# A change to a kernel

A Trainium2 kernel in raw Bass for eight cores. Each change is traced through the code before it is run; then its result is given, and at the end why.

## The inputs

From the reference program:

~~~python
D_MODEL = 2048
BATCH = 1
SEQ = 512
DEPTH = 1
CHUNK = 64
Q_BLOCK = 128
HEAD_DIM = 128
N_HEADS = D_MODEL // HEAD_DIM
A_HEADS = N_HEADS // 4
A_SUB = HEAD_DIM // 2
B_HEADS = N_HEADS // 2
B_KV_HEADS = B_HEADS // 4
WINDOW = 128
W_CHUNKS = WINDOW // CHUNK
C_HEADS = N_HEADS - A_HEADS - B_HEADS
IDX_HEADS = 8
IDX_DIM = 64
TOPK_MAX = 256
NUM_BUCKETS = 32
MAX_DISTANCE = 128
D_FF = 5632
CONV_W = 3
EPS = 1e-6
A_Q = A_HEADS * 2 * A_SUB
A_V = A_HEADS * HEAD_DIM
B_Q = B_HEADS * HEAD_DIM
B_KV = B_KV_HEADS * HEAD_DIM
C_Q = C_HEADS * HEAD_DIM
C_KV = HEAD_DIM
C_IQ = IDX_HEADS * IDX_DIM
IN_SIZES = (A_Q, A_Q, A_V, B_Q, B_KV, B_KV, C_Q, C_KV, C_KV, C_IQ, IDX_DIM, IDX_HEADS)
SPLIT_POINTS = tuple(int(s) for s in np.cumsum(IN_SIZES)[:-1])
D_IN = int(sum(IN_SIZES))
kernel_name = 'hybrid_parallel_heads_chunk_causal_encoder'
_drawn_inputs = setup_inputs
def setup_inputs(seed: int = 0) -> dict:
    key = jax.random.key(seed)
    ks = jax.random.split(key, 24)
    def nrm(k, shape, s):
        return jax.random.normal(k, shape, jnp.float32) * s
    def gain(k, shape):
        return 1.0 + 0.05 * jax.random.normal(k, shape, jnp.float32)
    return {
        'x': nrm(ks[0], (BATCH, SEQ, D_MODEL), 1.0),
        'rel_bias': nrm(ks[1], (NUM_BUCKETS, N_HEADS), 0.3),
        'norm1_g': gain(ks[2], (DEPTH, D_MODEL)),
        'w_in': nrm(ks[3], (DEPTH, D_MODEL, D_IN), D_MODEL ** -0.5),
        'a_q_norm': gain(ks[4], (DEPTH, A_SUB)),
        'a_k_norm': gain(ks[5], (DEPTH, A_SUB)),
        'a_lambda_q1': nrm(ks[6], (DEPTH, A_SUB), 0.1),
        'a_lambda_k1': nrm(ks[7], (DEPTH, A_SUB), 0.1),
        'a_lambda_q2': nrm(ks[8], (DEPTH, A_SUB), 0.1),
        'a_lambda_k2': nrm(ks[9], (DEPTH, A_SUB), 0.1),
        'a_subln': gain(ks[10], (DEPTH, HEAD_DIM)),
        'b_q_norm': gain(ks[11], (DEPTH, HEAD_DIM)),
        'b_k_norm': gain(ks[12], (DEPTH, HEAD_DIM)),
        'b_sinks': nrm(ks[13], (DEPTH, B_HEADS), 0.5),
        'c_q_norm': gain(ks[14], (DEPTH, HEAD_DIM)),
        'c_k_norm': gain(ks[15], (DEPTH, HEAD_DIM)),
        'w_out': nrm(ks[16], (DEPTH, D_MODEL, D_MODEL), D_MODEL ** -0.5),
        'norm2_g': gain(ks[17], (DEPTH, D_MODEL)),
        'w_up': nrm(ks[18], (DEPTH, D_MODEL, 2 * D_FF), D_MODEL ** -0.5),
        'conv_w': nrm(ks[19], (DEPTH, CONV_W, D_FF), CONV_W ** -0.5),
        'conv_b': nrm(ks[20], (DEPTH, D_FF), 0.02),
        'w_down': nrm(ks[21], (DEPTH, D_FF, D_MODEL), D_FF ** -0.5),
    }
def setup_inputs(seed=0):
    import zlib
    import numpy as np
    out = dict(_drawn_inputs(seed))
    spreads = {}
    factors = {'a_q_norm': 2.92,
     'a_lambda_q1': 157.688,
     'a_lambda_k2': 135.146,
     'b_q_norm': 8.0,
     'b_k_norm': 8.0,
     'b_sinks': 8.0,
     'c_q_norm': 8.0,
     'c_k_norm': 8.0,
     'conv_b': 5.46,
     'a_subln': 3.111,
     'a_lambda_k1': 5.055}
    for name, (base, spread) in spreads.items():
        noise = np.random.default_rng([zlib.crc32(name.encode()), seed]).standard_normal(out[name].shape)
        drawn = base * np.exp(spread * noise) if base else spread * noise
        out[name] = __import__('jax').numpy.asarray(drawn.astype(out[name].dtype))
    for name, factor in factors.items():
        out[name] = (out[name] * factor).astype(out[name].dtype)
    return out
~~~

## The kernel

This version passes the check below. Parts that the changes do not touch are left out, as marked.

~~~python
import math
import numpy as np
import concourse.bass as bass
from concourse import mybir
F32 = mybir.dt.float32
F32R = mybir.dt.float32r
ALU = mybir.AluOpType
ACT = mybir.ActivationFunctionType
AX = mybir.AxisListType
CORES = 8
P = 128
SEQ, D = 512, 2048
CHUNK = 64
HD = 128
A_SUB = HD // 2
IDX_HEADS, IDX_DIM = 8, 64
TOPK = 128
BUCKETS = 32
D_FF = 5632
# ... lines 20 to 24 left out
OWN = SEQ // CORES
ROWS = OWN + CONV_W - 1
TT = SEQ // P
KT = D // P
BLK = 512
COLS = D // BLK
HEADS = D // HD
SUPER = D_FF // BLK
FT = D_FF // P
BIAS_SPAN = 640
B_KEYS = 256
B_SLOT = SEQ - B_KEYS
MAX_DISTANCE = 128
FAR = (SEQ - ROWS + 1 - MAX_DISTANCE) // 4 * 4
B_NEAR = SEQ - 3 * CHUNK
W_IN_BLOCKS = [
# ... lines 41 to 50 left out
BLOCK = {name: b for b, (name, _, _) in enumerate(W_IN_BLOCKS)}
NORMS = {"ckv": (1, 128), "ak": (8, 64), "bkv": (2, 128), "aq": (8, 64), "cq": (4, 128), "bq0": (4, 128), "bq1": (4, 128)}
G1, G2, PA_Q, PA_K, PB_Q, PB_K, PC_Q, PC_K, PA_SUB, N_PARAMS = 0, 16, 32, 33, 34, 35, 36, 37, 38, 39
# ... lines 54 to 58 left out
OUT_TILES = [(g[0] + 2 * j, c) for g in GROUPS[:2] for c in range(COLS) for j in range(2)]
OUT_COLS_AT = len(OUT_TILES)
OUT_TILES += [(g[0] + 2 * j, c) for c in range(COLS) for g in GROUPS[2:] for j in range(2)]
OUT_COL_TILES = (len(OUT_TILES) - OUT_COLS_AT) // COLS
PAIRS = KT // 2
IN_TILES = PAIRS * len(W_IN_BLOCKS)
CKV_FIRST = 2
IN_ORDER = [(BLOCK["ckv"], j) for j in range(CKV_FIRST)]
for j in range(PAIRS):
    IN_ORDER += [(BLOCK["iq"], j)] + [(BLOCK["ckv"], j + CKV_FIRST)] * (j + CKV_FIRST < PAIRS)
for name in ("ak", "av", "aq", "bkv", "cq", "bq0", "bq1"):
    IN_ORDER += [(BLOCK[name], j) for j in range(PAIRS)]
TILE_NO = {(W_IN_BLOCKS[b][0], j): i for i, (b, j) in enumerate(IN_ORDER)}
LAST_OF = {b: TILE_NO[name, PAIRS - 1] for name, b in BLOCK.items()}
# ... lines 73 to 78 stand in the diff
UP_AT = OUT_AT + len(OUT_TILES)
DOWN_AT = UP_AT + 2 * PAIRS * SUPER
DOWN_PAIRS = FT // 2
TILES = DOWN_AT + COLS * DOWN_PAIRS
OUT_PARTS = [(c, slice(c * BLK, (c + 1) * BLK)) for c in range(COLS - 1)]
OUT_PARTS += [(COLS - 1, slice(n, n + BLK // 2)) for n in (D - BLK, D - BLK // 2)]
HI_RING = 5
AHEAD = HI_RING - 1
SOFT_RING, PT_RING, OT_RING = 4, 2, 3
SQ_RING = 8
# ... lines 89 to 96 stand in the diff
    return sum(n for _, n in W_IN_BLOCKS[IN_ORDER[i][0]][1]) if i < IN_TILES else BLK
def parts_of(i):
    return 4 if i < IN_TILES and W_IN_BLOCKS[IN_ORDER[i][0]][2] else 2
def program_steps():
# ... lines 101 to 104 left out
    for part, at in enumerate((1.25, 3, 6.75, 10)):
# ... lines 106 to 109 left out
    for name, norm, root, scale, turn, apart in (("ckv", 16.25, 17, 17.75, 19, 0.25), ("ak", 24, 25, 26, 28, 0.25), ("bkv", 48, 49.5, 52.5, 56, 0.5)):
# ... lines 111 to 125 left out
    for h in range(IDX_HEADS):
        put(19.25 + 0.5 * h, ("index", h))
    for r in range(TOPK // 8):
# ... lines 129 to 135 stand in the diff
    slots = [50, 52, 54, 56, 57.75, 59, 60.25, 64, 65.5, 67, 68.5, 70, 71.25, 72.75, 74, 75.25, 76.5, 78.75, 79.75, 80.75, 81.75, 82.75,
             83.75, 84.75]
    in_slot = GROUPS[0] + [None] * 3 + GROUPS[1] + [None] * 2 + HEAD_ORDER[8:] + [None] * 3
    in_slot = [HEAD_ORDER.index(f) if f is not None else None for f in in_slot]
    for s, at in enumerate(slots):
# ... lines 141 to 154 left out
    for c in range(COLS):
        at = OUT_AT + OUT_COLS_AT + OUT_COL_TILES * (c + 1)
# ... lines 157 to 167 left out
    for s in range(SUPER):
        at = UP_AT + 2 * PAIRS * (s + 1)
# ... lines 170 to 174 left out
    for n, (c, _) in enumerate(OUT_PARTS):
        at = DOWN_AT + DOWN_PAIRS * (c + 1)
# ... lines 177 to 210 left out
def shared_uses(steps):
    uses, former, at = {}, {}, 0
    banks = [4, 5, 6]
    one = {"ss", "rstd1q", "iw", "kturn", "ikturn", "qturn", "index", "turn", "values", "mix", "oturn", "xturn", "hturn", "hsum", "dup", "gturn", "uturn", "dfold"}
    for s in steps:
# ... lines 216 to 218 left out
        for part in range(need):
            b = banks[at % len(banks)]
            uses.setdefault(s, []).append((b, former.get(b), at + 1))
# ... lines 222 to 228 stand in the diff
    assert uses[("ss",)][0][1] is None
    nth, seen = {}, {}
    for s in steps:
# ... lines 232 to 239 left out
    for b in EVAC_ORDER:
        tiles = W_IN_BLOCKS[b][2]
# ... lines 242 to 244 left out
    for _, _, tiles in W_IN_BLOCKS:
# ... lines 246 to 251 left out
    at = (nc.sbuf_base + 63) // 64 * 64
# ... lines 253 to 258 left out
    def tensor(name, shape, dt, offset):
        return nc.alloc_sbuf_tensor_at(name, [P, *shape], dt, offset=offset)
    TILE = 2 * BLK * 4
    acts_at = place(2 * KT * SEQ * 4)
    hi_at = place(HI_RING * TILE)
    KEYS_SIZE = 26624
    keys_at = place(KEYS_SIZE)
    EARLY_SIZE = (TT * BLK + 2 * SEQ) * 4
    early_at = place(EARLY_SIZE)
    rows_at = place((HEADS + PT_RING * 4) * ROWS * 4 + SEQ * 4)
    natq_at = place(BLK * 4)
    late_at = place(2 * OT_RING * 4 * ROWS * 4)
# ... lines 271 to 278 left out
    par = tensor("par", [N_PARAMS], F32, place(N_PARAMS * 4))
    kmask_at = place(SEQ * 4)
    kmask_ac = tensor("kmask_ac", [SEQ], F32, kmask_at)
# ... lines 282 to 287 left out
    sink_exp, inv_sum, sinks, neg_sinks = column("sink_exp", 8), column("inv_sum", 8), column("sinks", 8), column("neg_sinks", 8)
    ratio = column("ratio", 8)
    far_bias = column("far_bias", HEADS)
    lam_sum, lam_exp, neg_lam = column("lam_sum", 2), column("lam_exp", 2), column("neg_lam", 2)
    ss2, ss2_sum, rstd2, flag = column("ss2", 4), column("ss2_sum", 1), column("rstd2", 1), column("flag", 1)
    rstd2g, rstd2_dup, halo_ss = column("rstd2g", 1), column("rstd2_dup", 1), column("halo_ss", 1)
# ... lines 294 to 329 stand in the diff
    MIX = 2 * 4 * ROWS * 4
    mixed = [tensor(f"mixed{n}", [2, 4, ROWS], F32, a) for n, a in enumerate((late_at + KT * ROWS * 4, pT_at))]
    assert 2 * OT_RING * 4 * ROWS * 4 >= KT * ROWS * 4 + MIX and PT_RING * 4 * ROWS * 4 >= MIX
# ... lines 333 to 345 left out
    x_sq = tensor("x_sq", [SQ_RING, TT, P], F32, keys_at)
# ... lines 347 to 350 left out
    x2T = tensor("x2T", [KT, ROWS], F32, X2_AT)
# ... lines 352 to 359 left out
    xq_own = tensor("xq_own", [KT, ROWS], F32, late_at)
# ... lines 361 to 364 left out
    g_nat = tensor("g_nat", [BLK], F32, late_at)
    d_nat = tensor("d_nat", [2, BLK], F32, late_at)
    u_nat = tensor("u_nat", [BLK], F32, late_at + 2048)
# ... lines 368 to 385 stand in the diff
    bias_dram = nc.dram_tensor("bias_dram", (HEADS, BIAS_SPAN), F32, kind="Internal").ap()
    def sem(name):
        return nc.alloc_semaphore(name)
    x_in = [sem(f"x_in{j}") for j in range(PAIRS)]
    x_second_in, last_half_in = sem("x_second_in"), sem("last_half_in")
    raw_in = {a: sem(f"raw_in{n}") for n, a in enumerate(used)}
# ... lines 392 to 397 left out
    x_hi_ready, x_ready, x_squared, sq_summed, ss_rows_ready = (sem("x_hi_ready"), sem("x_ready"), sem("x_squared"), sem("sq_summed"),
# ... lines 399 to 402 left out
    hi_ready, lo_ready, pair_done, in_full, in_evac, shared_full = (sem("hi_ready"), sem("lo_ready"), sem("pair_done"), sem("in_full"),
# ... lines 404 to 412 left out
    xq_ready, pad_ready, own_copied, rows_evac = sem("xq_ready"), sem("pad_ready"), sem("own_copied"), sem("rows_evac")
# ... lines 414 to 435 left out
    def wide(ap):
        return ap.bitcast(F32)
# ... lines 438 to 448 left out
        return nat[:, step[2], 0:g * w], (g, w), k_ss[:, step[2] * g:(step[2] + 1) * g]
    def every_head(rows, heads, size):
# ... lines 451 to 457 stand in the diff
    LAST_K_NORM = ("knorm", BLOCK["bkv"], TT - 1)
    def squares_of(step):
        return squares_first if norm_no[step] <= norm_no[LAST_K_NORM] else squares_then
    norm_no = {s: n for n, s in enumerate(s for s in steps if s[0] in ("knorm", "qnorm", "onorm"))}
    def tiles_evacuated(b, n=None):
        tiles = W_IN_BLOCKS[b][2]
        return evacs_before[b] + (n + 1 if n is not None else len(tiles) if tiles else 1)
    block = nc.Block()
    block.__enter__()
# ... lines 467 to 496 stand in the diff
                sp.dma_start(sinks[:], sinks_in).then_inc(lam_loaded, 16)
# ... lines 498 to 505 stand in the diff
        sp.wait_ge(stored, 16 * len(OUT_PARTS))
    @block.gpsimd
    def _(pool):
        pool.dma_start(hot[0:BUCKETS, :], one_hot).then_inc(table_loaded, 16)
        pool.dma_start(table[0:BUCKETS, :], rel_bias).then_inc(table_loaded, 16)
# ... lines 511 to 533 left out
        def inverse_root(out_ap, sums, n, ready):
            rows, cols = sums.shape
            first = OWN if sums.shape[0] == HALO else 0
# ... lines 537 to 539 left out
            nc.gpsimd.tensor_tensor(out_ap, scratch, minus_half[first:first + rows, 0:cols], ALU.pow).then_inc(ready, 1)
# ... lines 541 to 544 left out
        for step in steps:
# ... lines 546 to 552 left out
            elif kind == "kroot":
                b = step[1]
                tiles = W_IN_BLOCKS[b][2]
                g, w = NORMS[W_IN_BLOCKS[b][0]]
                pool.wait_ge(squares_used, norm_no[("knorm", b, tiles[-1])] + 1)
# ... lines 558 to 567 left out
            elif kind == "bias_load":
                dst, f0, heads, s0, near, _, logits_done = bias_tables[step[1]]
                pool.wait_ge(bias_stored, 16)
# ... lines 571 to 577 stand in the diff
                pool.wait_ge(selected, 1)
                pool.wait_ge(masks_loaded, 48)
                linked(nc.gpsimd.tensor_tensor(selection[0:ROWS, :], selection[0:ROWS, :], kmask_ac[0:ROWS, :], ALU.add))
# ... lines 581 to 598 left out
            elif kind == "resid":
                pool.wait_ge(pair_done, SOFT_END)
                pool.dma_start(resid[0:OWN, :], xq[0:OWN, :]).then_inc(resid_loaded, 16)
                pool.wait_ge(q_turned, len(q_norms))
                for c in range(COLS):
                    pool.dma_start(x_halo[HALO * c:HALO * (c + 1), :], xq[OWN:, c * BLK:(c + 1) * BLK]).then_inc(halo_loaded, 16)
                pool.dma_start(conv_par[:], conv_in).then_inc(conv_loaded, 16)
# ... lines 606 to 611 left out
            elif kind == "pad":
                pool.wait_ge(pair_done, KEYS_END)
                nc.gpsimd.memset(oT_pad[:], 0.0).then_inc(pad_ready, 1)
    @block.scalar
    def _(act):
        def copy(dst, src, ready=None, scale=1.0):
            ins = nc.scalar.activation(dst, src, ACT.Copy, scale=scale)
            if ready is not None:
                ins.then_inc(ready, 1)
        for step in steps:
# ... lines 622 to 624 left out
            if kind == "xsplit":
                k = step[1]
                j = k // 2
# ... lines 628 to 640 stand in the diff
            elif kind == "ss":
                act.wait_ge(sq_summed, KT // COL_GROUPS)
                copy(ss_rows[:], bank[uses[("ss",)][0][0]][:], ss_rows_ready)
# ... lines 644 to 646 left out
            elif kind == "evac":
                b = step[1]
                name, _, tiles = W_IN_BLOCKS[b]
                last = LAST_OF[b] + 1
                if name in ROW_BLOCKS:
                    act.wait_ge(q_turned, q_norms.index(b))
                    act.wait_ge(pair_done, last)
                    copy(natq[0:OWN, :], bank[ROW_BLOCKS[name][0]][0:OWN, :], own_copied)
                    continue
                if tiles is None:
                    act.wait_ge(pair_done, last)
# ... lines 658 to 667 left out
                for m, t in enumerate(tiles):
                    if m < len(tiles) - 1:
                        act.wait_ge(in_full, full_before[b] + m + 1)
                    else:
                        act.wait_ge(pair_done, last)
# ... lines 673 to 686 left out
            elif kind in ("knorm", "qnorm", "onorm"):
# ... lines 688 to 690 left out
                else:
                    name, _, tiles = W_IN_BLOCKS[step[1]]
                    if name in ROW_BLOCKS:
                        act.wait_ge(rows_evac, list(ROW_BLOCKS).index(name) + 1)
                    else:
                        act.wait_ge(in_evac, tiles_evacuated(step[1], tiles.index(step[2]) if tiles else None))
# ... lines 697 to 779 left out
            elif kind == "gevac":
                s = step[1]
                act.wait_ge(pair_done, UP_AT + 2 * PAIRS * (s + 1))
# ... lines 783 to 796 left out
            elif kind == "gelu":
                act.wait_ge(conv_ready, n)
                nc.scalar.activation(gelu_g[:], conv[:], ACT.Gelu).then_inc(gelu_ready, 1)
            elif kind == "uevac":
                s = step[1]
                act.wait_ge(pair_done, UP_AT + 2 * PAIRS * s + PAIRS)
# ... lines 803 to 807 left out
            elif kind == "devac":
                c = step[1]
                act.wait_ge(pair_done, DOWN_AT + DOWN_PAIRS * (c + 1))
# ... lines 811 to 817 left out
    def _(dve):
# ... lines 819 to 826 left out
        for step in steps:
# ... lines 828 to 830 left out
            if kind == "xsplit":
                k = step[1]
                dve.wait_ge(x_hi_ready, k + 1)
# ... lines 834 to 840 stand in the diff
                dve.wait_ge(hi_ready, i + 1)
                slot, m = slot_of[i], width(i)
                v.tensor_tensor(w_lo[slot][:, :, 0:m], w_raw[slot][:, :, 0:m], wide(w_hi[:, i % HI_RING, :, 0:m]),
                                ALU.subtract).then_inc(lo_ready, 1)
# ... lines 845 to 851 stand in the diff
                edge = natq[OWN:ROWS, :]
                dve.wait_ge(q_turned, q_norms.index(step[1]))
                dve.wait_ge(pair_done, LAST_OF[step[1]] + 1)
                linked(v.tensor_copy(edge, halo[0:HALO, :]))
                dve.wait_ge(own_copied, list(ROW_BLOCKS).index(name) + 1)
                linked(v.tensor_tensor(natq[0:OWN, :], own[OWN:, :], natq[0:OWN, :], ALU.add))
                settle()
                for g in range(1, COL_GROUPS):
                    first = P // COL_GROUPS * g
# ... lines 861 to 869 left out
            elif kind == "lam":
                for col, scale in ((PA_Q, -A_SUB ** -0.5), (PB_Q, -HD ** -0.5), (PC_Q, -HD ** -0.5)):
                    v.tensor_scalar(par[:, col:col + 1], par[:, col:col + 1], scale, None, ALU.mult)
                v.tensor_scalar(par[:, PA_SUB:PA_SUB + 1], par[:, PA_SUB:PA_SUB + 1], 1.0 - LAM_INIT, None, ALU.mult).then_inc(par_ready, 1)
# ... lines 874 to 883 left out
            elif kind == "ss":
                dve.wait_ge(shared_full, shared_value)
                v.tensor_copy(ss_x[:], bank[shared][:, 0:TT]).then_inc(ss_taken, 1)
# ... lines 887 to 892 left out
            elif kind in ("knorm", "qnorm", "onorm"):
                src, (g, w), sums = norm_source(step)
                dve.wait_ge(squares_ready, norm_no[step] + 1)
                v.tensor_reduce(sums, squares_of(step)[0:src.shape[0], 0:g * w].rearrange("p (g w) -> p g w", g=g), AX.X,
                                ALU.add).then_inc(squares_used, 1)
            elif kind == "kscale":
                _, b, t = step
                g, w = NORMS[W_IN_BLOCKS[b][0]]
                dve.wait_ge(k_rstd_ready, k_norms.index(b) + 1)
# ... lines 902 to 909 left out
            elif kind == "iqturn":
                for part, (b, _, _) in enumerate(uses[step]):
                    dve.wait_ge(iq_hi_ready, part + 1)
                    lo = iq_stack[IDX_DIM:, 4 * part:4 * part + 4, :]
                    v.tensor_tensor(lo, heads4(b)[IDX_DIM:], wide(lo), ALU.subtract).then_inc(iq_ready, 1)
# ... lines 915 to 940 left out
            elif kind == "scores":
# ... lines 942 to 944 left out
                if grp == "b":
                    keys, biases, first = B_KEYS, bias_b[(f - 4) // 4][0:ROWS, f % 4, :], neg_sinks[0:ROWS, f - 4:f - 3]
# ... lines 947 to 994 left out
            elif kind == "ohalo":
# ... lines 996 to 998 left out
                for g in range(COL_GROUPS):
                    first = P // COL_GROUPS * g
# ... lines 1001 to 1014 left out
            elif kind == "xgain":
# ... lines 1016 to 1018 left out
                own = bank[x_bank][:, 0:4 * OWN].rearrange("p (j r) -> p j r", j=4)
                v.tensor_tensor(x2T[:, 4 * c:4 * c + 4, 0:OWN], own, over(par[:, G2 + 4 * c:G2 + 4 * c + 4], 4, OWN), ALU.mult).then_inc(x2_ready, 1)
            elif kind == "root2":
                dve.wait_ge(resid_squared, COLS)
                v.tensor_reduce(ss2_sum[0:OWN, :], ss2[0:OWN, :], AX.X, ALU.add).then_inc(ss2_summed, 1)
# ... lines 1024 to 1055 left out
            elif kind == "dfold":
                dve.wait_ge(shared_full, shared_value)
                cols = resid[0:OWN, OUT_PARTS[step[1]][1]]
                v.tensor_tensor(cols, bank[shared][0:OWN, 0:cols.shape[1]], cols, ALU.add).then_inc(out_ready, 1)
    @block.tensor
    def _(pe):
# ... lines 1062 to 1065 left out
        def three(o, l_hi, l_lo, r_hi, r_lo, start, stop):
            nc.tensor.matmul(o, l_hi, r_hi, start=start, stop=False)
            nc.tensor.matmul(o, l_hi, r_lo, start=False, stop=False)
            return nc.tensor.matmul(o, l_lo, r_hi, start=False, stop=stop)
        def loaded(i, part):
# ... lines 1071 to 1077 stand in the diff
                ins = nc.tensor.matmul(bank[b][OWN * k:OWN * (k + 1), :], lhs(k), w_raw[slot_of[i]][:, k, :], start=first, stop=last)
            ins.then_inc(pair_done, 1)
        def own_rows(i, b, first, last, own_of):
            loaded(i, 0)
            for k in range(2):
                ins = nc.tensor.matmul(bank[b][OWN * k:OWN * (k + 1), :], own_of(k), w_raw[slot_of[i]][:, k, :], start=first, stop=last)
            return ins
        def halo_rows(i, b, first, last, halo_of):
            for n in range(2):
                for k in range(2):
                    stationary = halo_of(n, k)
                    at = P // COL_GROUPS * (2 * n + k)
                    ins = nc.tensor.matmul(bank[b][at:at + stationary.shape[-1], :], stationary, w_raw[slot_of[i - 1 + n]][:, k, :], start=first, stop=last)
                ins.then_inc(pair_done, 1)
        def rows_pair(i, part, product, b, first, last, emptied_by):
            k = part
            if part == 0:
                pe.wait_ge(lo_ready, i + 1)
                if first:
# ... lines 1097 to 1099 left out
            if part == 1:
                ins.then_inc(pair_done, 1)
        def mm(i, part):
            if i < IN_TILES:
                b, j = IN_ORDER[i]
                name, _, tiles = W_IN_BLOCKS[b]
                if name in ROW_BLOCKS:
                    if part == 0:
                        banks = ROW_BLOCKS[name]
                        if j == 0:
                            pe.wait_ge(xq_ready, 1)
# ... lines 1111 to 1113 left out
                        own_rows(i, banks[0], j == 0, j == PAIRS - 1, lambda k: xq_own[:, 2 * j + k, 0:OWN])
                        if j % 2:
                            halo_rows(i, banks[1], j == 1, j == PAIRS - 1, lambda n, k: xq_own[:, 2 * (j - 1 + n) + k, OWN:])
# ... lines 1117 to 1124 stand in the diff
                    pe.wait_ge(lo_ready, i + 1)
                if b == 0 and part % 2 == 0:
                    pe.wait_ge(x_ready, 2 * j + 2 if part or j == PAIRS - 1 else 2 * j + 1)
                last, m = j == PAIRS - 1, width(i)
                order = [(t, k) for t in tiles for k in range(2)] if last else [(t, k) for k in range(2) for t in tiles]
                for t, k in order[part * len(order) // 4:(part + 1) * len(order) // 4]:
# ... lines 1131 to 1137 stand in the diff
                if part == 3:
                    ins.then_inc(pair_done, 1)
            elif i < UP_AT:
# ... lines 1141 to 1156 left out
            elif i < DOWN_AT:
                s, n = divmod(i - UP_AT, 2 * PAIRS)
                half, j = divmod(n, PAIRS)
# ... lines 1160 to 1164 left out
                if half == 1:
                    b = GATE_BANKS[s % 2]
                    if part == 0:
                        loaded(i, 0)
                        if j == 0:
                            fresh(b)
                            acc_emptied[b] = (g_evac, s + 1)
                    ins = nc.tensor.matmul(bank[b][0:ROWS, :], x2T[:, 2 * j + part, :], w_raw[slot_of[i]][:, part, :],
                                           start=j == 0 and part == 0, stop=j == PAIRS - 1 and part == 1)
                    if part == 1:
                        ins.then_inc(pair_done, 1)
                elif part == 0:
                    b = UP_BANKS[s % 2]
                    if j == 0:
# ... lines 1179 to 1190 left out
        def transpose_rows(b, src, n, rows=ROWS):
# ... lines 1192 to 1195 left out
        for step in steps:
# ... lines 1197 to 1214 left out
            elif kind == "sumsq":
                part = step[1]
                pe.wait_ge(x_squared, COL_GROUPS * (part + 1))
# ... lines 1218 to 1228 left out
            elif kind == "rstd1q":
                pe.wait_ge(rstd1_ready, 1)
                nc.tensor.matmul(bank[shared][0:ROWS, 0:1], ident[:, P - ROWS:], rstd1[:, TT - 1:TT], start=True, stop=True).then_inc(shared_full, 1)
            elif kind == "iw":
                pe.wait_ge(in_evac, TT)
                nc.tensor.matmul(bank[shared][0:ROWS, 0:IDX_HEADS], reverse[:], nat[:, TT - 1, 256:256 + IDX_HEADS],
                                 start=True, stop=True).then_inc(shared_full, 1)
            elif kind == "kturn":
                _, b, j = step
                tiles = W_IN_BLOCKS[b][2]
# ... lines 1239 to 1250 left out
                pe.wait_ge(in_evac, tiles_evacuated(BLOCK["iq"]))
# ... lines 1252 to 1303 left out
            elif kind == "xturn":
                c = step[1]
                pe.wait_ge(resid_ready, c + 1)
                transpose_rows(shared, resid[:, c * BLK:(c + 1) * BLK], 4, OWN).then_inc(shared_full, 1)
# ... lines 1308 to 1325 left out
            elif kind == "dfold":
                pe.wait_ge(d_evac, n)
                c, cols = OUT_PARTS[step[1]]
                half = d_nat[:, c % 2, cols.start % BLK:(cols.stop - 1) % BLK + 1]
                nc.tensor.matmul(bank[shared][:, 0:half.shape[1]], fold[:], half, start=True, stop=True).then_inc(shared_full, 1)
    block.__exit__(None, None, None)
def masks(core):
    slot = np.arange(SEQ)[None, :]
    row = np.arange(ROWS)[:, None]
    first = OWN * (core + 1) - SEQ
# ... lines 1336 to 1341 left out
def bucket_one_hot():
    rel = np.arange(BIAS_SPAN) - (SEQ - 1)
    half, exact = BUCKETS // 2, BUCKETS // 4
# ... lines 1345 to 1349 left out
def kernel(**inputs):
# ... lines 1351 to 1354 left out
    def tiles(w):
        return w.reshape(-1, 2, P, w.shape[-1]).transpose(0, 2, 1, 3)
    def block_cols(b):
        return np.concatenate([a["w_in"][:, c:c + n] for c, n in W_IN_BLOCKS[b][1]], axis=1)
# ... lines 1359 to 1371 stand in the diff
        "lam": np.broadcast_to(np.stack([a[n] for n in ("a_lambda_q1", "a_lambda_k1", "a_lambda_q2", "a_lambda_k2")]), (P, 4, A_SUB)),
        "sinks": np.broadcast_to(a["b_sinks"], (P, len(a["b_sinks"]))),
        "far_bias": np.broadcast_to(a["rel_bias"][BUCKETS // 2 - 1], (P, HEADS)),
# ... lines 1375 to 1379 left out
    for core in range(CORES):
# ... lines 1381 to 1383 left out
        own = {
            "xT": keys.T.reshape(PAIRS, 2, P, TT, P).transpose(0, 2, 3, 1, 4),
            "xq": rows,
        }
# ... lines 1388 to 1394 stand in the diff
    trunk_kernel(nc, *args)
    r = run_bass_kernel_spmd(nc, [{f"in_{n}": m[n] for n in names} for m in in_maps], core_ids=list(range(CORES)))
    return np.concatenate([r.results[core]["out"][::-1] for core in range(CORES)]).reshape(1, SEQ, D)
~~~

## The check

Each version is built for the chip and then run in the instruction-level simulator with its race detector on. The run must end, and the outputs must be finite and agree with the reference within bounds. A version can fail by a data race, a semaphore race, a deadlock, NaN or inf, wrong values, a read of memory that it has not written, or a refusal by the build. The simulator fills memory that was never written with NaN and refuses most reads of bytes that still belong to an earlier tile.

## Change 1, to the kernel above

~~~diff
--- before.py
+++ after.py
@@ -73,6 +73,8 @@
 EVAC_ORDER = sorted(LAST_OF, key=LAST_OF.get)
 Q_BANK = {"iq": 7, "aq": 7}
 ROW_BLOCKS = {"cq": (0, 7), "bq0": (1, 2), "bq1": (7, 3)}
+WIDE_BLOCKS = [BLOCK[name] for name in ROW_BLOCKS]
+NARROW = [b for b in range(1, len(W_IN_BLOCKS)) if b not in WIDE_BLOCKS]
 OUT_BANKS, OUT_HALO = (0, 1, 7, 3), 2
 UP_BANKS, GATE_BANKS = (7, 2), (0, 1)
 OUT_AT = IN_TILES
@@ -89,8 +91,10 @@
 COL_GROUPS = 4
 B_HALF_END = TILE_NO["bkv", PAIRS // 2 - 1] + 1
 KEYS_END = LAST_OF[BLOCK["bkv"]] + 1
+WIDE_FROM = KEYS_END
 HALO = ROWS - OWN
 INDEX_END, XQ_BEGIN, A_END, C_END, C_SOFT_END, NAT_END, SOFT_END = 32, 45, 62, 70, 73, 57, 86
+SPARE_END = 70
 def group_of(f):
     return "a" if f < 4 else "b" if f < 12 else "c"
 def width(i):
@@ -129,7 +133,7 @@
         put(23 + 0.5 * r, ("topk", r))
     put(31.5, ("hide",))
     for n, load, parts in ((0, B_HALF_END, (46, 47)), (1, B_HALF_END, (48, 49)), (2, 52.5, (57, 58)), (3, 56.75, (62, 63)),
-                           (4, 66, (71,)), (5, 69.25, (75,))):
+                           (4, 66, (71,)), (5, SPARE_END + 0.25, (75,))):
         put(load, ("bias_load", n))
         for part, at in enumerate(parts):
             put(at, ("bias_mask", n, part))
@@ -222,7 +226,7 @@
             former[b] = (s, part)
             at += 1
     return uses
-def trunk_kernel(nc, xT, xq, w_ckv, w_in, w_out, w_up, w_down, par_in, conv_in, lam_in, sinks_in, far_in, rel_bias, one_hot,
+def trunk_kernel(nc, xT, xq, w_ckv, w_in, w_q, w_out, w_up, w_down, par_in, conv_in, lam_in, sinks_in, far_in, rel_bias, one_hot,
                  mask_ac, row_flag, out):
     steps = program_steps()
     uses = shared_uses(steps)
@@ -294,36 +298,38 @@
     ring = (nc.sbuf_usable_end - at) // TILE
     raw_at = place(ring * TILE)
     QUARTER, LO_AT = KT * P * 4, KT * SEQ * 4
-    acts_hi = tensor("acts_hi", [TT, KT, P], F32R, acts_at)
-    acts_lo = tensor("acts_lo", [TT, KT, P], F32R, acts_at + LO_AT)
-    x_raw = tensor("x_raw", [TT, KT, P], F32, acts_at + LO_AT)
-    halves = [acts_at + q * QUARTER for q in (2, 6)]
+    HALF_K = KT // 2
+    acts_hi = tensor("acts_hi", [2, TT, HALF_K, P], F32R, acts_at)
+    acts_lo = tensor("acts_lo", [2, TT, HALF_K, P], F32R, acts_at + LO_AT)
+    x_raw = tensor("x_raw", [2, TT, HALF_K, P], F32, acts_at + LO_AT)
+    def all_quarters(acts, k, n=1):
+        half, first = divmod(k, HALF_K)
+        return acts[:, half, :, first, :] if n == 1 else acts[:, half, :, first:first + n, :]
+    def quarter(acts, t, k):
+        return acts[:, k // HALF_K, t, k % HALF_K, :]
+    def both_halves(first, then, half):
+        return [acts_at + n * LO_AT + half * LO_AT // 2 + q * QUARTER // 2 for n in range(2) for q in range(first, then)]
+    halves = both_halves(2, 3, 0)
     bias = [tensor(f"bias{n}", [2, SEQ], F32, a) for n, a in enumerate(halves)]
-    bias_b = [tensor(f"bias_b{n}", [4, B_KEYS], F32, a) for n, a in enumerate(halves)]
+    bias_b = [tensor(f"bias_b{n}", [4, B_KEYS], F32, a) for n, a in enumerate((halves[0], raw_at))]
     soft = [tensor(f"soft{n}", [SOFT_RING // 2, SEQ], F32, a + QUARTER // 2) for n, a in enumerate(halves)]
     soft_b = tensor("soft_b", [SOFT_RING, B_KEYS], F32, halves[0] + QUARTER // 2)
     def slots(start, end):
         return [start + n * TILE for n in range((end - start) // TILE)]
     X2_AT = early_at + 4096 - KT * ROWS * 4
     assert X2_AT >= keys_at + 24576 and early_at == keys_at + KEYS_SIZE
-    def half_done(name, quarter_list, half):
-        places = [acts_at + q * QUARTER + half * QUARTER // 2 for q in quarter_list]
-        return TILE_NO[name, PAIRS // 2 * (half + 1) - 1] + 1, [a for p in places for a in slots(p, p + QUARTER // 2)]
-    more_slots = {}
-    for name, quarter_list in (("av", (0, 1, 4, 5)),):
-        for half in range(2):
-            done, places = half_done(name, quarter_list, half)
-            more_slots[done] = more_slots.get(done, []) + places
-    for done, places in ((INDEX_END, slots(early_at + 8192, early_at + EARLY_SIZE)), (A_END, slots(keys_at, keys_at + 16384)),
-                         (NAT_END, slots(early_at + 4096, early_at + 8192)), (C_END, slots(keys_at + 16384, keys_at + 20480)), (C_SOFT_END, slots(halves[1] + QUARTER // 2, halves[1] + QUARTER)),
-                         (SOFT_END, slots(keys_at + 20480, keys_at + 24576) + slots(halves[0], halves[0] + QUARTER) + slots(halves[1], halves[1] + QUARTER // 2)),
-                         (KEYS_END, slots(hi_at + TILE, hi_at + HI_RING * TILE)),
-                         (KEYS_END + 1, [a for q in (3, 7) for a in slots(acts_at + q * QUARTER, acts_at + (q + 1) * QUARTER)]),
-                         (UP_AT, slots(hi_at, hi_at + TILE))):
-        more_slots[done] = more_slots.get(done, []) + places
-    last_use = {a: UP_AT + 16 * 4 * n + 16 for n, a in enumerate(slots(keys_at, keys_at + FT * OWN * 4 + TILE - 1))}
-    early_slots = slots(late_at, late_at + 2 * OT_RING * 4 * ROWS * 4)
-    last_use |= {a: XQ_BEGIN for a in early_slots}
+    late_slot = slots(late_at, late_at + 2 * OT_RING * 4 * ROWS * 4)
+    ring_slots = slots(raw_at, raw_at + ring * TILE)
+    half_ends = [TILE_NO["av", PAIRS // 2 * (half + 1) - 1] + 1 for half in range(2)]
+    gated_from = {keys_at + n * TILE: UP_AT + 16 * 4 * n + 16 for n in range(3)}
+    SPARE = ring_slots[0]
+    wide_places = [(half_ends[half], a, TILES) for half in range(2) for a in both_halves(0, 1, half)]
+    wide_places += [(KEYS_END, hi_at + n * TILE, TILES) for n in (1, 3)]
+    wide_places += [(KEYS_END + 1, a, TILES) for a in both_halves(2, 3, 1)]
+    wide_places += [(A_END, a, min(gated_from.get(b, TILES) for b in (a, a + TILE))) for a in (keys_at, keys_at + 2 * TILE)]
+    wide_places += [(C_SOFT_END, halves[1], TILES), (SOFT_END, halves[0], TILES)]
+    single_places = [(INDEX_END, early_at + 2 * TILE, TILES), (NAT_END, early_at + TILE, TILES), (C_END, keys_at + 4 * TILE, TILES),
+                     (SOFT_END, keys_at + 5 * TILE, TILES), (SOFT_END, SPARE, TILES), (UP_AT, hi_at, TILES)]
     qT = tensor("qT", [HEADS, ROWS], F32, rows_at)
     pT_at = rows_at + HEADS * ROWS * 4
     pT = tensor("pT", [PT_RING, 4, ROWS], F32, pT_at)
@@ -368,18 +374,39 @@
     gelu_g = tensor("gelu_g", [4, OWN], F32, late_at + 4096)
     conv = tensor("conv", [4, OWN], F32, late_at + 4096 + 4 * OWN * 4)
     w_hi = tensor("w_hi", [HI_RING, 2, BLK], F32R, hi_at)
-    free = [(a, 0) for a in early_slots + slots(raw_at, raw_at + ring * TILE)]
-    slot_of, use_of, wait_of, used = [], [], [], {}
-    for i in range(TILES):
-        address, done = free[i]
+    free = [(a, 0) for a in late_slot + ring_slots]
+    slot_of, use_of, wait_of, landing_of, used = [], [], [], [], {}
+    def take(i, address, done, landing):
         slot_of.append(address)
         wait_of.append(done)
-        used[address] = used.get(address, 0) + 1
-        use_of.append(used[address])
-        for more in [address] + more_slots.get(i + 1, []):
-            if len(free) <= last_use.get(more, TILES):
-                free.append((more, i + 1))
+        landing_of.append(landing)
+        used[address] = used.get(address, 0) + (landing == address)
+        use_of.append(used[landing])
+    for i in range(WIDE_FROM):
+        address, done = free[i]
+        take(i, address, done, address)
+        if address not in late_slot or len(free) <= XQ_BEGIN:
+            free.append((address, i + 1))
+    left = {a: done for a, done in free[WIDE_FROM:] if a in ring_slots}
+    wide_places += [(max(left[a], left[a + TILE]), a, TILES) for a in ring_slots[1::2]]
+    single_places.append((left[SPARE], SPARE, SPARE_END))
+    for i in range(WIDE_FROM, TILES, 2):
+        double = min(p for p in wide_places if i + 2 <= p[2])
+        singles = sorted(p for p in single_places if i + 2 <= p[2])[:2]
+        if len(singles) == 2 and singles[1][0] < double[0]:
+            for n, (done, address, end) in enumerate(singles):
+                take(i + n, address, done, address)
+                single_places.remove((done, address, end))
+                single_places.append((i + 2, address, end))
+        else:
+            done, address, end = double
+            apart = i + 2 == TILES
+            for n in range(2):
+                take(i + n, address + n * TILE, done, address + n * TILE * apart)
+            wide_places.remove(double)
+            wide_places.append((i + 2, address, end))
     w_raw = {a: tensor(f"w_raw{n}", [2, BLK], F32, a) for n, a in enumerate(used)}
+    w_two = {a: tensor(f"w_two{n}", [4, BLK], F32, a) for n, a in enumerate(sorted({p[1] for p in wide_places}))}
     split_slots = list(dict.fromkeys(slot_of[:KEYS_END]))
     w_lo = {a: tensor(f"w_lo{n}", [2, BLK], F32R, a) for n, a in enumerate(split_slots)}
     bank = [nc.alloc_psum_tensor(f"bank{b}", [P, BLK], F32) for b in range(8)]
@@ -451,7 +478,7 @@
         return rows.rearrange("p (a s) -> p a s", a=1).to_broadcast([ROWS, heads, size])
     bias_tables = [(bias[n][0:ROWS], 2 * n, 2, 0, FAR, kmask_ac, 0) for n in range(2)]
     bias_tables += [(bias[n][0:ROWS], 12 + 2 * n, 2, 0, FAR, selection, 4 * (n + 1)) for n in range(2)]
-    bias_tables += [(bias_b[n][0:ROWS], 4 + 4 * n, 4, B_SLOT, B_NEAR, kmask_ac, 8 + 2 * (n + 1)) for n in range(2)]
+    bias_tables += [(bias_b[n][0:ROWS], 4 + 4 * n, 4, B_SLOT, B_NEAR, kmask_ac, 10 * (n == 0)) for n in range(2)]
     B_FIRST = soft_no[8]
     def soft_rows(a):
         return soft_b[:, a % SOFT_RING, :] if a >= B_FIRST else soft[a % SOFT_RING // 2][:, a % 2, :]
@@ -467,30 +494,37 @@
     @block.sync
     def _(sp):
         def load_tile(i):
+            b, j = IN_ORDER[i]
             if wait_of[i]:
                 sp.wait_ge(pair_done, wait_of[i])
-            if i < IN_TILES:
-                b, j = IN_ORDER[i]
-                src = w_in[(b - 1) * PAIRS + j] if b else w_ckv[j]
+            sp.dma_start(w_raw[slot_of[i]][:, :, 0:width(i)], w_in[NARROW.index(b) * PAIRS + j] if b else w_ckv[j]).then_inc(raw_in[landing_of[i]], 16)
+        def load_two(i):
+            sp.wait_ge(pair_done, max(wait_of[i:i + 2]))
+            if i < OUT_AT:
+                src = w_q[(i - WIDE_FROM) // 2]
             elif i < UP_AT:
-                src = w_out[i - OUT_AT]
+                src = w_out[(i - OUT_AT) // 2]
             elif i < DOWN_AT:
-                src = w_up[i - UP_AT]
+                src = w_up[(i - UP_AT) // 2]
             else:
-                src = w_down[i - DOWN_AT]
-            if i < TILES - 1:
-                sp.dma_start(w_raw[slot_of[i]][:, :, 0:width(i)], src).then_inc(raw_in[slot_of[i]], 16)
+                src = w_down[(i - DOWN_AT) // 2]
+            if landing_of[i] == landing_of[i + 1]:
+                sp.dma_start(w_two[slot_of[i]][:], src).then_inc(raw_in[landing_of[i]], 16)
+                return
+            sp.dma_start(w_raw[slot_of[i]][:], src[:, 0:2, :]).then_inc(raw_in[landing_of[i]], 16)
+            if i + 2 < TILES:
+                sp.dma_start(w_raw[slot_of[i + 1]][:], src[:, 2:4, :]).then_inc(raw_in[landing_of[i + 1]], 16)
             else:
                 for k in range(2):
-                    sp.dma_start(w_raw[slot_of[i]][:, k, :], src[:, k, :]).then_inc(last_half_in if k else raw_in[slot_of[i]], 16)
-        sp.dma_start(x_raw[:, :, 0, :], xT[0, :, :, 0, :]).then_inc(x_in[0], 16)
+                    sp.dma_start(w_raw[slot_of[i + 1]][:, k, :], src[:, 2 + k, :]).then_inc(last_half_in if k else raw_in[landing_of[i + 1]], 16)
+        sp.dma_start(all_quarters(x_raw, 0), xT[0, :, :, 0, :]).then_inc(x_in[0], 16)
         sp.dma_start(par[:], par_in).then_inc(par_loaded, 16)
         load_tile(0)
-        sp.dma_start(x_raw[:, :, 1, :], xT[0, :, :, 1, :]).then_inc(x_second_in, 16)
+        sp.dma_start(all_quarters(x_raw, 1), xT[0, :, :, 1, :]).then_inc(x_second_in, 16)
         for i in range(1, TILE_NO["iq", PAIRS - 1] + 1):
             b, j = IN_ORDER[i]
             if b == BLOCK["ckv"]:
-                sp.dma_start(x_raw[:, :, 2 * j:2 * j + 2, :], xT[j]).then_inc(x_in[j], 16)
+                sp.dma_start(all_quarters(x_raw, 2 * j, 2), xT[j]).then_inc(x_in[j], 16)
             load_tile(i)
             if i == TILE_NO["iq", 0]:
                 sp.dma_start(lam_rows[:], lam_in).then_inc(lam_loaded, 16)
@@ -498,8 +532,10 @@
         sp.dma_start(kmask_ac[0:ROWS, :], mask_ac).then_inc(masks_loaded, 16)
         sp.dma_start(flag[0:ROWS, :], row_flag).then_inc(masks_loaded, 16)
         sp.dma_start(far_bias[:], far_in).then_inc(masks_loaded, 16)
-        for i in range(TILE_NO["iq", PAIRS - 1] + 1, TILES):
+        for i in range(TILE_NO["iq", PAIRS - 1] + 1, WIDE_FROM):
             load_tile(i)
+        for i in range(WIDE_FROM, TILES, 2):
+            load_two(i)
         for n, (_, cols) in enumerate(OUT_PARTS):
             sp.wait_ge(out_ready, n + 1)
             sp.dma_start(out[:, cols], resid[0:OWN, cols]).then_inc(stored, 16)
@@ -571,7 +607,7 @@
                 if logits_done:
                     pool.wait_ge(logits_ready, logits_done)
                 else:
-                    pool.wait_ge(pair_done, B_HALF_END)
+                    pool.wait_ge(pair_done, SPARE_END if step[1] == 5 else B_HALF_END)
                 src = bass.AP(tensor=bias_dram.tensor, offset=f0 * BIAS_SPAN + near, ap=[[1, ROWS], [BIAS_SPAN, heads], [1, SEQ - near]])
                 pool.dma_start(dst[:, :, near - s0:], src).then_inc(bias_loaded[step[1]], 16)
             elif kind == "hide":
@@ -628,13 +664,13 @@
                 act.wait_ge(x_second_in if k == 1 else x_in[j], 16)
                 if k == 0:
                     act.wait_ge(par_loaded, 16)
-                copy(acts_hi[:, :, k, :], x_raw[:, :, k, :], x_hi_ready, par[:, G1 + k:G1 + k + 1])
+                copy(all_quarters(acts_hi, k), all_quarters(x_raw, k), x_hi_ready, par[:, G1 + k:G1 + k + 1])
                 if k >= SQ_RING:
                     act.wait_ge(sq_summed, (k - SQ_RING) // COL_GROUPS + 1)
-                nc.scalar.activation(x_sq[:, k % SQ_RING], x_raw[:, :, k, :], ACT.Square).then_inc(x_squared, 1)
+                nc.scalar.activation(x_sq[:, k % SQ_RING], all_quarters(x_raw, k), ACT.Square).then_inc(x_squared, 1)
             elif kind == "split":
                 i = step[1]
-                act.wait_ge(raw_in[slot_of[i]], 16 * use_of[i])
+                act.wait_ge(raw_in[landing_of[i]], 16 * use_of[i])
                 if i >= HI_RING:
                     act.wait_ge(pair_done, i - HI_RING + 1)
                 copy(w_hi[:, i % HI_RING, :, 0:width(i)], w_raw[slot_of[i]][:, :, 0:width(i)], hi_ready)
@@ -834,7 +870,7 @@
                 dve.wait_ge(x_squared, k + 1)
                 if k == 0:
                     dve.wait_ge(par_loaded, 16)
-                v.scalar_tensor_tensor(acts_lo[:, :, k, :], x_raw[:, :, k, :], par[:, G1 + k:G1 + k + 1], wide(acts_hi[:, :, k, :]),
+                v.scalar_tensor_tensor(all_quarters(acts_lo, k), all_quarters(x_raw, k), par[:, G1 + k:G1 + k + 1], wide(all_quarters(acts_hi, k)),
                                        ALU.mult, ALU.subtract).then_inc(x_ready, 1)
             elif kind == "split":
                 i = step[1]
@@ -845,7 +881,7 @@
             elif kind == "xq":
                 dve.wait_ge(pair_done, XQ_BEGIN + 1)
                 own = slice(P - ROWS, P)
-                v.tensor_tensor(xq_own[:], wide(acts_hi[:, TT - 1, :, own]), wide(acts_lo[:, TT - 1, :, own]), ALU.add).then_inc(xq_ready, 1)
+                v.tensor_tensor(xq_own.rearrange("p (h k) r -> p h k r", h=2), wide(acts_hi[:, :, TT - 1, :, own]), wide(acts_lo[:, :, TT - 1, :, own]), ALU.add).then_inc(xq_ready, 1)
             elif kind == "evac" and W_IN_BLOCKS[step[1]][0] in ROW_BLOCKS:
                 name = W_IN_BLOCKS[step[1]][0]
                 own, halo = (bank[b] for b in ROW_BLOCKS[name])
@@ -1071,7 +1107,7 @@
             if part and i == TILES - 1:
                 pe.wait_ge(last_half_in, 16)
             elif part == 0:
-                pe.wait_ge(raw_in[slot_of[i]], 16 * use_of[i])
+                pe.wait_ge(raw_in[landing_of[i]], 16 * use_of[i])
         def two_halves(i, b, lhs, first, last):
             for k in range(2):
                 loaded(i, k)
@@ -1117,8 +1153,8 @@
                     return
                 if tiles is None:
                     def product(k, hi, lo, start, stop):
-                        return three(bank[Q_BANK[name]][0:ROWS, :], acts_hi[:, TT - 1, 2 * j + k, P - ROWS:],
-                                     acts_lo[:, TT - 1, 2 * j + k, P - ROWS:], hi, lo, start, stop)
+                        return three(bank[Q_BANK[name]][0:ROWS, :], quarter(acts_hi, TT - 1, 2 * j + k)[:, P - ROWS:],
+                                     quarter(acts_lo, TT - 1, 2 * j + k)[:, P - ROWS:], hi, lo, start, stop)
                     rows_pair(i, part, product, Q_BANK[name], j == 0, j == PAIRS - 1, (in_evac, tiles_evacuated(b)))
                     return
                 if part == 0:
@@ -1131,7 +1167,7 @@
                     if j == 0 and k == 0:
                         fresh(t)
                         acc_emptied[t] = (in_evac, tiles_evacuated(b, tiles.index(t)))
-                    ins = three(bank[t][:, 0:m], acts_hi[:, t, 2 * j + k, :], acts_lo[:, t, 2 * j + k, :], w_hi[:, i % HI_RING, k, 0:m],
+                    ins = three(bank[t][:, 0:m], quarter(acts_hi, t, 2 * j + k), quarter(acts_lo, t, 2 * j + k), w_hi[:, i % HI_RING, k, 0:m],
                                 w_lo[slot_of[i]][:, k, 0:m], j == 0 and k == 0, last and k == 1)
                     if last and k == 1 and t != tiles[-1]:
                         ins.then_inc(in_full, 1)
@@ -1359,13 +1395,16 @@
     w_out = np.stack([tiles(a["w_out"][f * HD:(f + 2) * HD, c * BLK:(c + 1) * BLK])[0] for f, c in OUT_TILES])
     w_up = tiles(a["w_up"]).reshape(PAIRS, P, 2, 2, SUPER, BLK)[:, :, :, ::-1].transpose(4, 3, 0, 1, 2, 5).reshape(-1, P, 2, BLK)
     w_down = tiles(a["w_down"]).reshape(DOWN_PAIRS, P, 2, COLS, BLK).transpose(3, 0, 1, 2, 4).reshape(-1, P, 2, BLK)
+    def two_by_two(w):
+        return w.reshape(-1, 2, P, 2, BLK).transpose(0, 2, 1, 3, 4).reshape(-1, P, 4, BLK)
     def gain(name):
         v = a[name]
         return (np.concatenate([v, v]) if len(v) < P else v).reshape(-1, P).T
     shared = {
         "w_ckv": tiles(block_cols(0)),
-        "w_in": np.concatenate([tiles(block_cols(b)) for b in range(1, len(W_IN_BLOCKS))]),
-        "w_out": w_out, "w_up": w_up, "w_down": w_down,
+        "w_in": np.concatenate([tiles(block_cols(b)) for b in NARROW]),
+        "w_q": two_by_two(np.concatenate([tiles(block_cols(b)) for b in WIDE_BLOCKS])),
+        "w_out": two_by_two(w_out), "w_up": two_by_two(w_up), "w_down": two_by_two(w_down),
         "par": np.concatenate([gain(n) for n in ("norm1_g", "norm2_g", "a_q_norm", "a_k_norm", "b_q_norm", "b_k_norm", "c_q_norm",
                                                  "c_k_norm", "a_subln")], axis=1),
         "conv": np.concatenate([a["conv_w"], a["conv_b"][None]]).reshape(4, FT, P).transpose(2, 1, 0),
@@ -1388,7 +1427,7 @@
         own["mask_ac"], own["row_flag"] = masks(core)
         in_maps.append(shared | {n: np.ascontiguousarray(v) for n, v in own.items()})
     nc = bacc.Bacc("TRN2", target_bir_lowering=False, num_devices=CORES, dynamic_dma_scratch_size=4096)
-    names = ["xT", "xq", "w_ckv", "w_in", "w_out", "w_up", "w_down", "par", "conv", "lam", "sinks", "far_bias", "rel_bias", "one_hot",
+    names = ["xT", "xq", "w_ckv", "w_in", "w_q", "w_out", "w_up", "w_down", "par", "conv", "lam", "sinks", "far_bias", "rel_bias", "one_hot",
              "mask_ac", "row_flag"]
     args = [nc.dram_tensor(f"in_{n}", in_maps[0][n].shape, F32, kind="ExternalInput").ap() for n in names]
     args.append(nc.dram_tensor("out", (OWN, D), F32, kind="ExternalOutput").ap())
~~~

### Trace

1. The hunks, in order.
   - `WIDE_BLOCKS`, `NARROW`, `WIDE_FROM` and `SPARE_END = 70` are new. `bias_load` 5 moves to 70.25.
   - `w_q` is a new argument.
   - `acts_hi`, `acts_lo` and `x_raw` become `[2, TT, HALF_K, P]`. `halves` moves, and `bias_b[1]` goes to `raw_at`.
   - Slot lists become `wide_places` and `single_places`. `landing_of` and `w_two` are new.
   - Table 4 waits for 10 logits; table 5 waits for `pair_done` 70.
   - SP gets `load_two`. ACT and PE wait on `raw_in[landing_of[i]]`.
   - Activation reads go through `all_quarters` and `quarter`; the `xq` operands get one more dim.
   - The host packs weights with `two_by_two`.

2. Numbers. QUARTER is 16·128·4 = 8192, LO_AT is 32768, TILE is 4096. One (half, t) piece holds 8·128·4 = 4096 bytes. Nine blocks of eight pairs give IN_TILES = 72. By `IN_ORDER`: ckv/iq 0–15, ak 16–23, av 24–31, aq 32–39, bkv 40–47, cq 48–55, bq0 56–63, bq1 64–71. So B_HALF_END = 44 and KEYS_END = WIDE_FROM = 48. OUT has 32 tiles, UP_AT = 104, DOWN_AT = 104+176 = 280, TILES = 368. Every boundary from 48 on is even, so no double load straddles two arrays.

3. Does the layout agree everywhere? k=0 gives half 0, first 0; k=7 gives (0,7); k=8 gives (1,0); k=15 gives (1,7). The load of j=3 covers k=6,7, and j=4 covers 8,9, so a pair never crosses a half. Its destination is [P,4,2,128], matching `xT[j]`. `x_raw` and `acts_lo` share one base and shape, so the in-place subtraction stays elementwise. `quarter(...)[:, P - ROWS:]` slices a [P,128] piece to 66 columns. This agrees.

4. Is the new `xq` operand legal? Output is [P,2,8,66], and inputs are [P,2,8,66] with steps 4096, 128, 1. That is three free dims, and the Trainium skill's page on DVE scalar operands gives tensor_tensor three 3-D patterns. h and k in `xq_own` form k=8h+k', the same order `quarter` uses. Legal and in the right order.

5. Are `halves` free in time? `both_halves(2, 3, 0)` gives acts_at+8192 and acts_at+40960. Bias (4096 bytes) covers t=2, half 0; its last reader is bkv pair 3, tile 43, and the load waits for `pair_done` 44. Soft lies on t=3, half 0, which `xq` still reads at `pair_done` 46. Could soft be written before that read? Soft work starts at slot 50, after the cq tiles begin; PE does `pe.wait_ge(xq_ready, 1)` at tile 48, and later PE results that softmax needs follow it. The read is finished.

6. The first wide places. Half 0, t=0,1 is offered at 28 and half 1 at 32, the ends of av's halves. Those are the old quarters 0,1,4,5: eight tiles before, four doubles now. t=2,3 of half 1 is offered at 49. Reaching 49 needs tile 48's matmul, which needs `xq_ready`; bkv finished at 48. Closed by `pe.wait_ge(xq_ready, 1)`.

7. Other places. `w_hi` slots 1..4 are doubles at hi_at+TILE and hi_at+3·TILE from 48, after tile 47, the last split. keys_at and keys_at+8192 come at 62 with ends min(120,184) = 120 and min(248,TILES) = 248. `i + 2 <= p[2]` makes the last use at most tiles 118 and 119, while the gated output of super 0 follows `pair_done` 120. The single tiles at INDEX_END, NAT_END, C_END and SOFT_END keep their old addresses and times, SPARE aside.

8. halves[1] is now offered whole at C_SOFT_END 73, where its bias part formerly waited for 86. Is anyone still reading it? `bias_b[1]` has left it. Table 3 (bias[1]) serves logits 10 and 11, whose soft rows, 10%4//2 = 1 and 11%4//2 = 1, are in soft[1]. Soft[1] was already released at 73, and those rows cannot be consumed before their logits were formed from bias[1]. Closed.

9. SPARE. `bias_b[1]` is 4·256·4 = 4096 bytes, exactly ring slot 0. The early entry ends at 70, so its last tiles are at most 68 and 69. In `halo_rows` the second `ins.then_inc(pair_done, 1)` follows all reads of both tiles, so 70 covers them. Pool waits `SPARE_END if step[1] == 5`. It returns at SOFT_END 86, the release `bias_b[1]` had before. Table 4 keeps `10 * (n == 0)` = 10, and table 5 gets 0 and takes the else branch. The mask step's lines are left out.

10. Landing counts. A double at a: n=0 raises used[a] by one; n=1 adds 0 to used[a+TILE] and appends used[a]. One DMA into `w_two[a]` adds 16, and both tiles wait for 16·used[a]. Ring slot a continues its count from the narrow phase. Can two DMAs be in flight on one semaphore? Reuse is entered as i+2, so `pair_done` has passed both tiles, each of which waited for the full count. The Trainium skill's DMA page asks for the full 16 per in-flight buffer, and this satisfies it.

11. Deadlock by slots? Tiles 48,50 take waits 28; 52,54 take 32 unless ring leftovers come sooner; then 48, 49 and i+2 entries. A middle trip near 100 chooses the smallest done value from more than a dozen doubles, far below i. Two singles are taken only if the second is below the double. SP waits for the max of the two, at most i. No cycle.

12. Does every ring slot stand in `left`? Each has one outstanding entry in the queue, so free[48:] names each once. `ring_slots[1::2]` needs a+TILE to exist, so an odd ring. `ring` depends on omitted placements; no printed line shows it even.

13. Last trip, i=366: `apart` is true and landings differ. Tile 366 loads from src[:, 0:2]; tile 367 loads k=0 on `raw_in` and k=1 on `last_half_in`, matching `loaded`. Tile 366 waits only on `raw_in`. Correct.

14. Host. `two_by_two` yields [n, P, tile, k, BLK] flattened to [P,4,BLK]; rows 0,1 are tile i and rows 2,3 are i+1. cq, bq0 and bq1 are 512 wide, and (i-48)//2 runs 0..11. `NARROW.index(b)` matches the concatenation order. The names and signature both put `w_q` after `w_in`.

15. Forecast: the riskiest new access is `bias_b[1]` in ring slot 0; `pool.wait_ge(pair_done, SPARE_END ...)` with the end of 70 closes it. No fault shows. Ring parity and the hidden mask lines remain the residual risk.

Verdict before the run: it passes the check (chance of passing: 83 in 100).

### Result

The version read memory that it had not written, or went out of bounds.

~~~text
RuntimeError: Attempt to read data for sbuf tensor w_raw20_159 (id: 116) accessed memory that's potentially conflicting with
  - w_two0_188 (line 264, 
~~~

## Trying a fix

The message, cut after `(line 264,`, refuses a read through `w_raw20` of bytes that conflict with `w_two0`; 159, 188 and 116 are its own labels. `w_two0` is the lowest double place, `acts_at`, offered at 28 and taken by tile 48. The narrow phase names one late slot and the ring, likely 19, so index 20 is also `acts_at`. `load_two`, added by the change, writes 16 KiB-per-two-rows packs through `w_two`, while `own_rows` reads through the separately allocated `w_raw[slot_of[i]]`. Waiting is not what fails: the bytes were written under another tensor. Writer and readers need one tensor. Making `w_raw` a view of `w_two` in every double place also covers `halo_rows`, `two_halves`, the up product, narrow ring loads and any left-out reader, which patching each printed read would not.

~~~diff
--- before.py
+++ after.py
@@ -406,6 +406,13 @@
             wide_places.remove(double)
             wide_places.append((i + 2, address, end))
-    w_raw = {a: tensor(f"w_raw{n}", [2, BLK], F32, a) for n, a in enumerate(used)}
     w_two = {a: tensor(f"w_two{n}", [4, BLK], F32, a) for n, a in enumerate(sorted({p[1] for p in wide_places}))}
+    w_raw = {}
+    for n, a in enumerate(used):
+        if a in w_two:
+            w_raw[a] = w_two[a][:, 0:2, :]
+        elif a - TILE in w_two:
+            w_raw[a] = w_two[a - TILE][:, 2:4, :]
+        else:
+            w_raw[a] = tensor(f"w_raw{n}", [2, BLK], F32, a)
     split_slots = list(dict.fromkeys(slot_of[:KEYS_END]))
     w_lo = {a: tensor(f"w_lo{n}", [2, BLK], F32R, a) for n, a in enumerate(split_slots)}
~~~

Both halves of each double are now read under the tensor that the DMA writes, and narrow loads into those ring slots use the same views. The double places are disjoint and no single place lies inside one, so each address has one owner. Addresses, waits and counts stay. The new risk is slicing a view where a whole tensor stood; the printed uses are plain slices. A later fault in the reused places could still have been hidden. Chance of passing: 80 in 100.

The patched version passed the check.

The run confirms that one name for writer and readers satisfies the check. The patched version was not run on a chip. The patch only quiets the check: addresses, waits and the double loads are as before, and nothing is given up. "16 KiB-per-two-rows packs" is false: `w_two` has four rows of 512 floats, 8 KiB per partition, 4 KiB per two rows. The ring of 19 and the up product's operand were guessed from left-out lines.

## Why change 1 failed

The checker's rule is that, for most reads, bytes last written through one tensor are to be read through that tensor or a view of it, even where another has the same addresses. It is drawn from the message and from the stated check, which refuses most reads of bytes that still belong to an earlier tile. Before the change, `load_tile` wrote each weight tile through `w_raw`, the name under which ACT and DVE read the raw tiles that are split, and the PE those that are not.

By the code, rows 0 and 1 of `w_two` occupy the 4096 bytes at a, and rows 2 and 3 those at a+TILE, exactly where the two `w_raw` tensors lay. The PE also waits for the full 16 per load, which the Trainium skill's DMA page says means that all data has landed. A chip would therefore read the right bytes; the failing version was not run on one.

The trace in hindsight. Step 10 missed the fault. It wrote "One DMA into `w_two[a]` adds 16, and both tiles wait for 16·used[a]" and closed on counts and addresses. Those counts hold, but it assumed that a write through `w_two` also serves a read through `w_raw`, and never asked under which name the bytes were written.

The printed code shows the mismatch. Both names come from separate `tensor(...)` calls at overlapping offsets, and the change left the operands of `own_rows`, `halo_rows`, `two_halves` and the gate matmul as they were.

Step 13 considered tiles 366 and 367, which really are loaded through `w_raw`, but did not compare that with the ordinary doubles. Step 15's sentence "No fault shows" was false, and so was the verdict that the version passes. Its choice of `bias_b[1]` as the riskiest access was misplaced: the patched version leaves that access and its wait alone and passes.

To carry over. When a change merges two loads into one DMA through a new, wider tensor laid over the old ones, check that every reader of those bytes uses the name that was written, or a view of it. Matching addresses and semaphore counts do not satisfy this checker.
